# A change to a kernel

A Trainium2 kernel in raw Bass. Each change is traced through the code before it is run; then its result is given, and at the end why.

## The inputs

From the reference program:

~~~python
D_MODEL = 1024
BATCH = 1
SEQ = 256
DEPTH = 1
DEC_BATCH = 1
DEC_SEQ = 1024
PAST_LEN = 128
GRID_W = 64
HEAD_DIM = 64
N_Q_HEADS = 8
N_KV_HEADS = 2
ATTN_WIDTH = N_Q_HEADS * HEAD_DIM
KV_WIDTH = N_KV_HEADS * HEAD_DIM
Q_BLOCK = 128
ROPE_THETA = 10000.0
GLA_HEADS = 4
GLA_DK = 64
GLA_DV = 128
GLA_KW = GLA_HEADS * GLA_DK
GLA_VW = GLA_HEADS * GLA_DV
GLA_LOWRANK = 16
GLA_GATE_NORM = 16.0
GLA_CHUNK = 64
N_EXPERTS = 16
EXPERT_FF = 1024
EC_CAPACITY = 2
PLE_DIM = 256
NORM_EPS = 1e-6
IN_WIDTH = (ATTN_WIDTH + 2 * KV_WIDTH + 2 * GLA_KW + 2 * GLA_VW
            + 2 * GLA_LOWRANK + 2 * D_MODEL)
kernel_name = "hybrid_gqa_gla_ec_encoder"
_drawn_inputs = setup_inputs
def setup_inputs(seed: int = 0) -> dict:
    key = jax.random.key(seed)
    ks = jax.random.split(key, 32)
    f32 = jnp.float32
    nrm = lambda k, s, sc: jax.random.normal(k, s, f32) * sc
    gain = lambda k, s: 1.0 + 0.02 * jax.random.normal(k, s, f32)
    D = D_MODEL
    return {
        "x_prompt": nrm(ks[0], (BATCH, SEQ, D), 1.0),
        "x_sample": nrm(ks[1], (DEC_BATCH, DEC_SEQ, D), 1.0),
        "p_prompt": nrm(ks[2], (DEPTH, BATCH, SEQ, PLE_DIM), 1.0),
        "p_sample": nrm(ks[3], (DEPTH, DEC_BATCH, DEC_SEQ, PLE_DIM), 1.0),
        "g_mix": gain(ks[4], (DEPTH, D)),
        "w_in": nrm(ks[5], (DEPTH, D, IN_WIDTH), D ** -0.5),
        "q_norm": gain(ks[6], (DEPTH, HEAD_DIM)),
        "k_norm": gain(ks[7], (DEPTH, HEAD_DIM)),
        "w_af": nrm(ks[8], (DEPTH, GLA_LOWRANK, GLA_KW), GLA_LOWRANK ** -0.5),
        "b_af": nrm(ks[9], (DEPTH, GLA_KW), 0.1),
        "w_ab": nrm(ks[10], (DEPTH, GLA_LOWRANK, GLA_KW), GLA_LOWRANK ** -0.5),
        "b_ab": nrm(ks[11], (DEPTH, GLA_KW), 0.1),
        "gla_norm": gain(ks[12], (DEPTH, GLA_DV)),
        "w_attn_up": nrm(ks[13], (DEPTH, ATTN_WIDTH, D), ATTN_WIDTH ** -0.5),
        "w_gla_up": nrm(ks[14], (DEPTH, GLA_VW, D), GLA_VW ** -0.5),
        "w_out": nrm(ks[15], (DEPTH, D, D), D ** -0.5),
        "g_moe": gain(ks[16], (DEPTH, D)),
        "w_router": nrm(ks[17], (DEPTH, D, N_EXPERTS), D ** -0.5),
        "w_gate_e": nrm(ks[18], (DEPTH, N_EXPERTS, D, EXPERT_FF), D ** -0.5),
        "w_up_e": nrm(ks[19], (DEPTH, N_EXPERTS, D, EXPERT_FF), D ** -0.5),
        "w_down_e": nrm(ks[20], (DEPTH, N_EXPERTS, EXPERT_FF, D), EXPERT_FF ** -0.5),
        "g_ple": gain(ks[21], (DEPTH, D)),
        "w_ple_gate": nrm(ks[22], (DEPTH, D, D), D ** -0.5),
        "w_ple_proj": nrm(ks[23], (DEPTH, PLE_DIM, D), PLE_DIM ** -0.5),
        "g_final": gain(ks[24], (D,)),
    }
def setup_inputs(seed=0):
    import zlib
    import numpy as np
    out = dict(_drawn_inputs(seed))
    spreads = {}
    factors = {'g_mix': 3.544,
     'q_norm': 8.0,
     'k_norm': 8.0,
     'b_af': 4.315,
     'b_ab': 4.243,
     'gla_norm': 6.504,
     'g_moe': 3.565,
     'g_ple': 8.0,
     'g_final': 2.852}
    for name, (base, spread) in spreads.items():
        noise = np.random.default_rng([zlib.crc32(name.encode()), seed]).standard_normal(out[name].shape)
        drawn = base * np.exp(spread * noise) if base else spread * noise
        out[name] = __import__('jax').numpy.asarray(drawn.astype(out[name].dtype))
    for name, factor in factors.items():
        out[name] = (out[name] * factor).astype(out[name].dtype)
    return out
~~~

## The kernel

This version passes the check below. Parts that the changes do not touch are left out, as marked.

~~~python
from contextlib import ExitStack
import concourse.bass as bass
from concourse import mybir
ALU = mybir.AluOpType
ACT = mybir.ActivationFunctionType
F32 = mybir.dt.float32
F32R = mybir.dt.float32r
U32 = mybir.dt.uint32
I32 = mybir.dt.int32
AX = mybir.AxisListType
ds = bass.ds
P = 128
D = 1024
KT = D // P
N_SAMPLE, N_PROMPT = 1024, 256
T = N_SAMPLE + N_PROMPT
# ... lines 17 to 19 left out
HEADS, KV_HEADS, HD = 8, 2, 64
QKV_W = (HEADS + 2 * KV_HEADS) * HD
GLA_H, DK, DV, LORA, CHUNK = 4, 64, 128, 16, 64
# ... lines 23 to 25 left out
WB = 256
# ... lines 27 to 29 left out
MID_BLOCKS = 5
# ... lines 31 to 34 left out
E = 16
FF = 1024
CAP_S, CAP_P = 2 * N_SAMPLE // E, 2 * N_PROMPT // E
CAP = CAP_S + CAP_P
PLE = 256
CW = 256
# ... lines 41 to 44 left out
        self.sem, self.steps, self.at, self.i = sem, steps, 0, 0
    def turn(self, i):
        assert self.at in (0, self.steps), (self.at, self.steps)
        self.at, self.i = 0, i
    def step(self, ins):
        ins.then_inc(self.sem, 1)
        self.at += 1
# ... lines 52 to 56 left out
        self.nc, self.ctx, self.io = nc, ctx, io
        self.in_use, self.old = [], []
        self.ps = ctx.enter_context(nc.psum_tensor("ps", [P, 8, 512], F32))
        self.ident = ctx.enter_context(nc.sbuf_tensor("ident", [P, P], F32))
# ... lines 61 to 66 left out
    def bank(self, n, width=512):
# ... lines 68 to 71 left out
    def sems(self, name, n):
        return [self.sem(f"{name}{b}") for b in range(n)]
    def kept_sems(self, name, n):
        return [self.nc.alloc_semaphore(name=f"{name}{b}") for b in range(n)]
# ... lines 76 to 96 left out
class HeldWeights:
    def __init__(self, source):
        self.source = source.rearrange("(k p) n -> p k n", p=P)
        self.kt = self.source.shape[1]
    def place(self, core, mem, tag):
        self.hi, self.lo = (mem.enter_context(core.nc.sbuf_tensor(f"{tag}_{half}", [P, self.kt, D], F32R)) for half in ("hi", "lo"))
class Splitter:
    def __init__(self, core, tag, pieces):
        self.pieces = pieces
        self.loaded = core.kept_sems(f"{tag}_loaded", len(pieces))
        self.high_done, self.done = core.kept_sems(f"{tag}_split", 2)
    def load(self, eng, n):
        w, k, c, raw = self.pieces[n]
        eng.dma_start(raw, w.source[:, k, c]).then_inc(self.loaded[n], 16)
    def wait_piece(self, eng, n):
        eng.wait_ge(self.done, n + 1)
    def high(self, act, n):
        w, k, c, raw = self.pieces[n]
        act.wait_ge(self.loaded[n], 16)
        act.activation(w.hi[:, k, c], raw, ACT.Copy).then_inc(self.high_done, 1)
    def low(self, eng, n):
        w, k, c, raw = self.pieces[n]
        eng.wait_ge(self.high_done, n + 1)
        eng.tensor_tensor(w.lo[:, k, c], raw, w.hi[:, k, c].bitcast(F32), ALU.subtract).then_inc(self.done, 1)
    def wait(self, eng):
        eng.wait_ge(self.done, len(self.pieces))
def nth(first, i=0, per=0):
# ... lines 124 to 127 left out
        sb = lambda name, dt: [mem.enter_context(core.nc.sbuf_tensor(f"{name}{b}", [P, KT, WB], dt)) for b in range(2)]
        self.raw = mem.enter_context(core.nc.sbuf_tensor("w_raw", [P, KT, WB], F32))
        self.hi, self.lo = sb("w_hi", F32R), sb("w_lo", F32R)
        self.blocks = core.io["w_blk"]
        self.loaded, self.high_done, self.low_done, self.used = (core.kept_sems("w_" + x, 2) for x in "loaded high low used".split())
    def load(self, eng, block):
        n, b, use = block
        eng.wait_ge(self.low_done[1 - b], use + b)
        n = n if isinstance(n, int) else ds(n, 1)
        src = self.blocks[n:n + 1] if isinstance(n, int) else self.blocks[n]
        eng.dma_start(self.raw[:, :, :], src.rearrange("o p k c -> (o p) k c")).then_inc(self.loaded[b], 16)
    def high(self, act, block):
        _, b, use = block
        act.wait_ge(self.loaded[b], use * 16 + 16)
        act.wait_ge(self.used[b], use)
        act.activation(self.hi[b][:, :, :], self.raw[:, :, :], ACT.Copy).then_inc(self.high_done[b], 1)
    def low(self, eng, block):
        _, b, use = block
        eng.wait_ge(self.high_done[b], use + 1)
        eng.tensor_tensor(self.lo[b][:, :, :], self.raw[:, :, :], self.hi[b][:, :, :].bitcast(F32),
                          ALU.subtract).then_inc(self.low_done[b], 1)
    def ready(self, pe, block):
        _, b, use = block
        pe.wait_ge(self.low_done[b], use + 1)
def stage_norm_and_token_major(core, ah, al, ring):
    nc, io = core.nc, core.io
    with ExitStack() as mem:
        sb = lambda name, shape, dt=F32: mem.enter_context(nc.sbuf_tensor(name, shape, dt))
# ... lines 156 to 160 left out
        SLOTS = 5
# ... lines 162 to 172 left out
        done = core.sems("tm_done", SLOTS)
        read = core.sems("tm_read", SLOTS)
# ... lines 175 to 228 left out
            def turn(t):
                act.wait_ge(tr_done, t + 1)
                act.activation(ah[:, :, tokens(t)], turned, ACT.Copy).then_inc(hi_done, 1)
            def product(m):
                (n, t), s, use = order[m], m % SLOTS, m // SLOTS
                if t < NT - 1:
                    act.wait_ge(done[s], signals(m) + 1)
                else:
                    act.wait_ge(ring.used[n % 2], n // 2 + 1)
                act.wait_ge(stored[s], use * 16)
                act.activation(out[:, s, :], core.bank(s, WB), ACT.Copy).then_inc(read[s], 1)
# ... lines 240 to 255 left out
            def turn(t):
                dve.wait_ge(hi_done, t + 1)
                dve.tensor_tensor(al[:, :, tokens(t)], turned, ah[:, :, tokens(t)].bitcast(F32), ALU.subtract).then_inc(lo_done, 1)
# ... lines 259 to 261 left out
            def product(m):
                (n, t), s, use = order[m], m % SLOTS, m // SLOTS
                pool.wait_ge(read[s], use + 1)
                pool.dma_start(core.tm[n, t], out[:, s, :]).then_inc(stored[s], 16)
# ... lines 266 to 270 left out
            def turn(t):
                if t == 0:
                    pe.wait_ge(s_const, 32)
                pe.wait_ge(xn_done[t % 2], t // 2 + 1)
                pe.wait_ge(lo_done, t)
                for k in range(KT):
                    last = pe.transpose(turned[:, k, :], xn[:, t % 2, k * P:(k + 1) * P], core.ident[:, :])
                last.then_inc(tr_done, 1)
# ... lines 279 to 290 left out
    nc, io = core.nc, core.io
# ... lines 292 to 295 left out
        sb = lambda name, shape, dt=F32: mem.enter_context(nc.sbuf_tensor(name, shape, dt))
# ... lines 297 to 319 left out
        PASSES = (MID_BLOCKS - 1) // 2
# ... lines 321 to 448 left out
def stage_attention(core, ah, al, ring, qt, kt, v):
    nc = core.nc
    ROUNDS = KV_HEADS
    with core.stage_memory() as mem:
        sb = lambda name, shape, dt=F32: mem.enter_context(nc.sbuf_tensor(name, shape, dt))
        fm_out = sb("a_fm_out", [P, 2, T])
        qs = sb("a_qs", [P, 2, T])
        ks = sb("a_ks", [P, T])
# ... lines 457 to 460 left out
        at = sb("a_at", [P, T])
# ... lines 462 to 465 left out
        JB, CH = GATE_BLOCKS // ROUNDS, len(CHUNKS_512)
        groups = [(j, t, c) for j in range(JB) for t in range(2) for c in range(CH)]
# ... lines 468 to 490 left out
        g_done = core.sem("a_g_done")
# ... lines 492 to 684 left out
def stage_gla(core, split_up):
    nc, io = core.nc, core.io
    HP, NCH = GLA_HP, T // CHUNK
    SEAM = N_SAMPLE // CHUNK
    FLAT = HP * T
    with core.stage_memory() as mem:
        sb = lambda name, shape, dt=F32: mem.enter_context(nc.sbuf_tensor(name, shape, dt))
# ... lines 692 to 722 left out
        ps = core.ps
        TWOS = PAIRS // 2
        TWO = [(a, h) for a in range(2) for h in range(GLA_H)]
        slot = lambda bank, a, h: ps[:, bank, (2 * a + h // 2) * P:(2 * a + h // 2 + 1) * P]
# ... lines 727 to 731 left out
        S = {n: core.sem("g_s_" + n) for n in names.split()}
# ... lines 733 to 928 left out
            def gather(l, twos):
                for n in twos:
                    use = l * TWOS + n
                    dve.wait_ge(S["lvl_mm"], use + 1)
                    for par in range(2):
                        dve.copy_predicated(att[:, 2 * n:2 * n + 2, par::2, :],
                                            mask[:, l, :].unsqueeze(1).unsqueeze(1).broadcast_to((P, 2, 2, P)),
                                            spread(2 * (use % 2) + par)).then_inc(S["lvl_read"], 1)
# ... lines 937 to 1000 left out
        def _(pool):
# ... lines 1002 to 1012 left out
            first = chunks(bb)[:, :, 0:1].broadcast_to((P, HP * NCH, CHUNK))
# ... lines 1014 to 1021 left out
def stage_merge(core, top, w_up, split_up, early):
    nc, io = core.nc, core.io
    with core.stage_memory() as mem:
        sb = lambda name, shape, dt=F32: mem.enter_context(nc.sbuf_tensor(name, shape, dt))
# ... lines 1026 to 1028 left out
        split_up.pieces = [piece[:3] + (places[(0, 1, 2, 1)[n]],) for n, piece in enumerate(split_up.pieces)]
# ... lines 1030 to 1035 left out
        place = lambda n: places[n].rearrange("p k c -> p (k c)")
# ... lines 1037 to 1048 left out
        S = one("const first_x_in xh xl mlo gate")
        S["x_in"] = core.kept_sems("m_s_x_in", 1)[0]
        S2 = two("up prod sum mhi out x1 sq ms rt xn tr xt rt_mm nmax ex aff aff_tr aff_out")
# ... lines 1052 to 1055 left out
        ps = core.ps
# ... lines 1057 to 1060 left out
        FT = KT
# ... lines 1062 to 1092 left out
        def _(pool):
# ... lines 1094 to 1099 left out
            def store(c):
                for b in range(2):
                    rows = ds(c * CW + b * P, P)
# ... lines 1103 to 1123 left out
        def walk(split, up, tail, out, late, loop):
# ... lines 1125 to 1143 left out
        def _(pe):
            def split(c):
                pass
            def up(c, fts=range(FT)):
                pe.wait_ge(S["xl"], c + 1)
                for ft in fts:
# ... lines 1150 to 1152 left out
                    cols = slice(ft * P, (ft + 1) * P)
# ... lines 1154 to 1159 left out
            def out(c):
                split_out.wait(pe)
                for b in range(2):
# ... lines 1163 to 1165 left out
                    for n in range(2):
                        for k in range(KT):
                            rows, cols = slice(b * P, (b + 1) * P), slice(n * 512, (n + 1) * 512)
# ... lines 1169 to 1191 left out
        def _(act):
            def gate(c, ft):
# ... lines 1194 to 1196 left out
            def split(c):
# ... lines 1198 to 1241 left out
        def _(dve):
            def split(c):
                if isinstance(c, int) and c == 0:
                    split_up.low(dve, 0)
                dve.wait_ge(S["xh"], c + 1)
                dve.tensor_tensor(xl[:, :, :], x[:, :, :], xh[:, :, :].bitcast(F32), ALU.subtract).then_inc(S["xl"], 1)
                if first_pass(c):
                    split_up.low(dve, 1)
                    split_up.low(dve, 2)
# ... lines 1251 to 1267 left out
            def low(c, ft):
                b, use = ft % 2, c * (FT // 2) + ft // 2
                dve.wait_ge(S2["mhi"][b], use + 1)
                dve.tensor_tensor(ml[:, ft, :], gates[:, ft % GS, 0, :], mh[:, ft, :].bitcast(F32), ALU.subtract).then_inc(S["mlo"], 1)
# ... lines 1272 to 1305 left out
class TopK:
    def __init__(self, core, mem, aff):
        sb = lambda name, shape, dt=F32: mem.enter_context(core.nc.sbuf_tensor(name, shape, dt))
        self.core, self.aff = core, aff
        self.val = sb("t_val", [E, CAP])
        self.pos = sb("t_pos", [E, CAP], U32)
        self.chain = Chain(core.kept_sems("t_chain", 1)[0], 0)
        self.rounds = [(slice(0, N_SAMPLE), n) for n in range(0, CAP_S, 8)] + [(slice(N_SAMPLE, T), n) for n in range(CAP_S, CAP, 8)]
        self.at = 0
        self.tr_done, self.done = core.kept_sems("t_done", 2)
    def place_results(self, core, mem):
        sb = lambda name, shape, dt=F32: mem.enter_context(core.nc.sbuf_tensor(name, shape, dt))
        self.posf = sb("t_posf", [E, CAP])
        self.idx = (sb("idx_s", [CAP_S, E], U32), sb("idx_p", [CAP_P, E], U32))
        self.gate = (sb("gate_s", [CAP_S, E]), sb("gate_p", [CAP_P, E]))
# ... lines 1321 to 1327 left out
    def rest(self, dve):
        link = lambda ins: self.chain.link(dve, ins)
        val, pos, posf, ps = self.val, self.pos, self.posf, self.core.ps
# ... lines 1331 to 1337 left out
        dve.tensor_copy(self.gate[1][:, :], ps[0:CAP_P, 3, 0:E]).then_inc(self.done, 1)
        dve.wait_ge(self.done, 1)
    def tensor(self, pe):
        pe.wait_ge(self.chain.sem, 3 * (CAP // 8) + 2)
        i16, ps = self.core.ident[0:E, 0:E], self.core.ps
        pe.transpose(ps[:, 0, 0:E], self.posf[:, 0:CAP_S], i16)
# ... lines 1344 to 1399 stand in the diff
                pool.wait_ge(S["x_tr"], e * XG)
                for g, size, _ in groups:
                    pool.tensor_copy(at_get[g][:, :], idx[g][:, ds(e, 1)]).then_inc(S["get_ready"], 1)
                pool.wait_ge(S["get_ready"], e * 2 + 2)
                for g, size, _ in groups:
                    pool.nop(nofuse=True)
                    pool.indirect_dma_start(rows[g][:, :], None, core.xm, bass.IndirectOffsetOnAxis(ap=at_get[g][:, 0:1], axis=0)
                                            ).then_inc(S["rows_in"], 16)
            def add(e):
                pool.wait_ge(S["added"], e * 32)
# ... lines 1410 to 1558 stand in the diff
        x = sb("l_x", [P, 2, D])
        xn = sb("l_xn", [P, 2, D])
        g1, g2 = sb("l_gain", [P, D]), sb("l_gain_final", [P, D])
        p = sb("l_p", [P, 2, PLE])
        AT = KT + PT
        th, tl = sb("l_th", [P, 2, AT, P], F32R), sb("l_tl", [P, 2, AT, P], F32R)
# ... lines 1565 to 1570 stand in the diff
        c2 = [Chain(core.sem(f"l_chain_b{b}"), 1 + NEWTON) for b in range(2)]
        ps = core.ps
        tbanks = [range(0, 4), range(4, 8), range(8, AT)]
        H = NT // 2
        block = mem.enter_context(nc.Block())
        def walk(norm, turn, gate, proj, close, loop):
# ... lines 1577 to 1596 left out
        def _(sp):
            def load(i, b):
                rows = ds(i * 2 * P + b * P, P)
                sp.wait_ge(S2["res"][b], i)
                sp.wait_ge(S2["tr"][b], i)
                sp.dma_start(x[:, b, :], core.x_res[rows, :]).then_inc(S2["x_in"][b], 16)
                sp.dma_start(p[:, b, :], io["p"][rows, :]).then_inc(S2["x_in"][b], 16)
            def store(i, b):
# ... lines 1605 to 1610 stand in the diff
            with sp.Fori(0, H - 1) as i:
                for b in range(2):
                    load(i + 1, b)
# ... lines 1614 to 1619 left out
        def _(pe):
            def turn(i, b):
                pe.wait_ge(S2["xn"][b], i + 1)
                pe.wait_ge(S2["lo"][1 - b], i + b)
                for n, ks in enumerate(tbanks):
                    for k in ks:
                        src = xn[:, b, k * P:(k + 1) * P] if k < KT else p[:, b, (k - KT) * P:(k - KT + 1) * P]
                        last = pe.transpose(ps[:, n, (k - ks[0]) * P:(k - ks[0] + 1) * P], src, core.ident[:, :])
                last.then_inc(S2["tr"][b], 1)
            def product(b, first, w, bank):
                for half in range(2):
                    cols = slice(half * 512, (half + 1) * 512)
                    for k in range(w.kt):
                        last = split3(pe, ps[:, bank + half, :], (th[:, b, first + k, :], tl[:, b, first + k, :]),
                                      (w.hi[:, k, cols], w.lo[:, k, cols]), k == 0, k == w.kt - 1)
                return last
            def gate(i, b):
                pe.wait_ge(S2["lo"][b], i + 1)
# ... lines 1638 to 1643 stand in the diff
        @block.scalar
        def _(act):
            def norm(i, b):
                act.wait_ge(S2["x_in"][b], i * 32 + 32)
                act.activation(sig[:, b, :], x[:, b, :], ACT.Square, accum_out=st[:, b, 0:1]).then_inc(S2["sq"][b], 1)
                act.wait_ge(S2["ms"][b], i + 1)
                act.activation(st[:, b, 2:3], st[:, b, 1:2], ACT.Sqrt).then_inc(S2["rt"][b], 1)
            def turn(i, b):
                act.wait_ge(S2["tr"][b], i + 1)
                act.wait_ge(S2["proj"][b], i)
                for n, ks in enumerate(tbanks):
# ... lines 1655 to 1660 stand in the diff
                act.activation(sig[:, b, :].rearrange("p (a n) -> p a n", a=2), ps[:, 3:5, :], ACT.Sigmoid).then_inc(S2["sig"][b], 1)
            def close(i, b):
                act.wait_ge(S2["res"][b], i + 1)
                act.activation(sig[:, b, :], y[:, b, :], ACT.Square, accum_out=st[:, b, 4:5]).then_inc(S2["sq2"][b], 1)
# ... lines 1665 to 1668 left out
        def _(dve):
            dve.wait_ge(S["const"], 32)
            def rstd(i, b, chain, at, ms, rt, sq):
                s = lambda n: st[:, b, at + n:at + n + 1]
                dve.wait_ge(S2[sq][b], i + 1)
                dve.tensor_scalar(s(1), s(0), 1.0 / D, EPS, ALU.mult, ALU.add).then_inc(S2[ms][b], 1)
# ... lines 1675 to 1683 left out
            def turn(i, b):
                dve.wait_ge(S2["hi"][b], i + 1)
                for n, ks in enumerate(tbanks):
                    t = slice(ks[0], ks[0] + len(ks))
# ... lines 1688 to 1693 stand in the diff
                dve.wait_ge(S2["proj"][b], i + 1)
                dve.wait_ge(S2["out"][b], i * 16)
                dve.tensor_tensor(halves(y), halves(sig), ps[:, 5:7, :], ALU.mult).then_inc(S2["mul"][b], 1)
                dve.wait_ge(S2["mul"][b], i + 1)
                dve.tensor_tensor(y[:, b, :], y[:, b, :], x[:, b, :], ALU.add).then_inc(S2["res"][b], 1)
# ... lines 1699 to 1701 left out
def program(nc, io, stages=None):
    with ExitStack() as ctx:
        core = Core(nc, ctx, io)
# ... lines 1705 to 1715 left out
        with ExitStack() as tail_mem:
            aff_hidden = tail_mem.enter_context(nc.sbuf_tensor("aff_hidden", [P, T], F32))
            top = TopK(core, tail_mem, aff_hidden[0:E, :])
            with ExitStack() as early_mem:
                early = early_mem.enter_context(nc.sbuf_tensor("early", [P, KT, WB], F32))
                w_up = HeldWeights(io["w_up"])
                split_up = Splitter(core, "m_up", [(w_up, slice(0, KT), slice(c * WB, (c + 1) * WB), early[:, :, :])
                                                   for c in range(D // WB)])
                stage_gla(core, split_up)
# ... lines 1725 to 1734 stand in the diff
    out = {"ident": np.eye(P, dtype=np.float32)}
    out["x"] = np.concatenate([w["x_sample"][0], w["x_prompt"][0]])
    out["g_mix"] = w["g_mix"][0]
    for name in ("q_norm", "k_norm", "w_router", "w_gate_e", "w_up_e", "w_down_e", "w_out", "w_ple_gate", "w_ple_proj",
# ... lines 1739 to 1766 left out
    cols = np.concatenate([qkv, lv, lq_lk, lr, lora, pad, gates], axis=1)
    out["w_blk"] = np.ascontiguousarray(cols.reshape(KT, P, W_BLOCKS, WB).transpose(2, 1, 0, 3))
    return out
def kernel(**inputs):
# ... lines 1771 to 1775 left out
    io = {n[3:]: nc.dram_tensor(n, a.shape, mybir.dt.from_np(a.dtype), kind="ExternalInput").ap() for n, a in arrays.items()}
    io["out"] = nc.dram_tensor("out", (T, D), F32, kind="ExternalOutput").ap()
# ... lines 1778 to 1780 left out
~~~

## The check

Each version is built for the chip and then run in the instruction-level simulator with its race detector on. The run must end, and the outputs must be finite and agree with the reference within bounds. A version can fail by a data race, a semaphore race, a deadlock, NaN or inf, wrong values, a read of memory that it has not written, or a refusal by the build. The simulator fills memory that was never written with NaN and refuses most reads of bytes that still belong to an earlier tile. The race detector takes semaphore waits and drains, with what follows from them, as order. Queue order serves between TensorE's matmuls and transposes, except in the row-tile case below; on another engine it does not order a compute instruction's write after an earlier compute instruction's read, whatever the distance. It also counts as data races, when nothing orders them, two engines on one PSUM bank and 32-partition quadrant, reads included; two matmuls from different row tiles of one tiling mode into one bank and quadrant; and two Pool instructions in which different Q7 cores both read or both write the same 16 partitions, the cores being counted from each operand's start partition. A wait on an engine's compute instruction covers its earlier compute instructions. Most reads of SBUF or PSUM bytes last written under another tensor's name are refused, padding included.

## Change 1, to the kernel above

~~~diff
--- before.py
+++ after.py
@@ -1344,56 +1344,75 @@
         pe.transpose(ps[0:CAP_P, 1, 0:E], self.posf[:, CAP_S:CAP], i16)
         pe.transpose(ps[:, 2, 0:E], self.val[:, 0:CAP_S], i16)
         pe.transpose(ps[0:CAP_P, 3, 0:E], self.val[:, CAP_S:CAP], i16).then_inc(self.tr_done, 1)
-def stage_experts(core, top, spare, ahead, w_mem):
+def stage_experts(core, top, spare, w_ahead, w_mem):
     nc, io = core.nc, core.io
     FB = FF // WB
     FT, DT = FF // P, D // P
+    HL, HALF_N = 2 * CAP, 256
     groups = ((0, CAP_S, 0), (1, CAP_P, CAP_S))
-    for tag, w in zip(("w_ple_gate", "w_ple_proj"), ahead):
-        w.place(core, w_mem, tag)
+    w_ahead.place(core, w_mem, "w_ple_gate")
     with core.stage_memory() as mem:
         sb = lambda name, shape, dt=F32: mem.enter_context(nc.sbuf_tensor(name, shape, dt))
         top.place_results(core, mem)
         idx, gate = top.idx, top.gate
-        w_gu = [sb(f"e_w_gu{n}", [P, 2, KT, WB]) for n in range(FB)]
-        w_d = [sb(f"e_w_d{n}", [P, KT, WB]) for n in range(FB)]
+        RING, BLOCKS = 4, 3 * FB
+        PASSES = BLOCKS // RING
+        raw = [sb(f"e_raw{n}", [P, KT, WB]) for n in range(RING)]
+        w_hi = [sb(f"e_w_hi{n}", [P, KT, WB], F32R) for n in range(RING)]
+        w_lo = [sb(f"e_w_lo{n}", [P, KT, WB], F32R) for n in range(RING)]
         rows = [sb("e_rows_s", [CAP_S, D]), sb("e_rows_p", [CAP_P, D])]
-        x = sb("e_x", [P, KT, CAP])
-        h = spare[:, :].rearrange("p (k c) -> p k c", c=CAP)
-        sig = sb("e_sig", [P, 2, CAP])
+        x = sb("e_x", [P, KT, HL], F32R)
+        h = sb("e_h", [P, KT, HL], F32R)
         yt = sb("e_yt", [P, 2, CAP])
         y = [sb("e_y_s", [CAP_S, D]), sb("e_y_p", [CAP_P, D])]
         at_get = [sb("e_at_get_s", [CAP_S, 1], U32), sb("e_at_get_p", [CAP_P, 1], U32)]
         at_put = [sb("e_at_put_s", [CAP_S, 1], U32), sb("e_at_put_p", [CAP_P, 1], U32)]
-        gu_in, gu_used = core.sems("e_gu_in", FB), core.sems("e_gu_used", FB)
-        d_in, d_used = core.sems("e_d_in", FB), core.sems("e_d_used", FB)
-        names = "get_ready rows_in x_tr x_read put_ready added y_tr y_read"
+        g_sum, sig, u_sum, hidden = (spare[:, n * 2 * CAP:(n + 1) * 2 * CAP].rearrange("p (b c) -> p b c", b=2) for n in range(4))
+        loaded, high_done, low_done, used = (core.sems("e_w_" + n, RING) for n in "loaded high low used".split())
+        names = "get_ready x_tr x_hi x_lo put_ready y_tr y_read g_done u_done dn_done"
         S = {n: core.sem("e_s_" + n) for n in names.split()}
-        S2 = {n: core.sems("e_s_" + n, 2) for n in "gu sig silu hid dn dn_read".split()}
-        w_gate, w_proj = ahead
-        splitter = Splitter(core, "e_ahead", [(w_gate, slice(0, KT), slice(n * WB, (n + 1) * WB), w_d[n][:, :, :]) for n in range(FB)]
-                            + [(w_proj, slice(k, k + 1), slice(0, D), (rows, y)[k][0][:, :].rearrange("p (o c) -> p o c", o=1))
-                               for k in range(2)])
+        S["rows_in"], S["added"] = core.kept_sems("e_s_dma", 2)
+        S2 = {n: core.sems("e_s_" + n, 2) for n in "g_copy u_copy dn_copy g_sum u_sum sig silu hid h_hi h_lo dn_read".split()}
+        splitter = Splitter(core, "e_ahead", [(w_ahead, slice(0, KT), slice(n * WB, (n + 1) * WB), raw[n][:, :, :]) for n in range(RING)])
         ps = core.ps
+        X_BANK, Y_BANK, QUARTER = 6, 7, D // 4
         x_groups = ((0, range(0, 3)), (2, range(3, 6)), (4, range(6, 8)))
         XG = len(x_groups)
-        x_bank = lambda n: n % 2
-        UP_AT = 256
+        x_group_after = {at: n for n, (at, _) in enumerate(x_groups)}
+        PAIRS_W = BLOCKS // 2
+        block_use = lambda e, j: (j % RING, e * PASSES + j // RING)
         block = mem.enter_context(nc.Block())
+        def walk(split, hidden_pair, down_pair, loop):
+            def expert(e, more):
+                for q in range(PAIRS_W):
+                    nxt = (e, q + 1) if q + 1 < PAIRS_W else (e + 1, 0)
+                    step = (lambda n: split(nxt[0], 2 * nxt[1] + n)) if q + 1 < PAIRS_W or more else (lambda n: None)
+                    if q < FB:
+                        hidden_pair(e, q, step)
+                    else:
+                        down_pair(e, q - FB, step, more)
+            split(0, 0)
+            split(0, 1)
+            with loop(0, E - 1) as e:
+                expert(e, True)
+            expert(E - 1, False)
         @block.sync
         def _(sp):
-            cols = lambda w, e, n: w[ds(e, 1), :, n * WB:(n + 1) * WB].rearrange("o (k p) c -> (o p) k c", p=P)
-            for n in range(len(splitter.pieces)):
+            for n in range(RING):
                 splitter.load(sp, n)
+            splitter.wait(sp)
             with sp.Fori(0, E) as e:
-                for n in range(FB):
-                    sp.wait_ge(gu_used[n], e)
-                    for m, w in enumerate(("w_gate_e", "w_up_e")):
-                        sp.dma_start(w_gu[n][:, m, :, :], cols(io[w], e, n)).then_inc(gu_in[n], 16)
-                splitter.wait(sp)
-                for n in range(FB):
-                    sp.wait_ge(d_used[n], e)
-                    sp.dma_start(w_d[n][:, :, :], cols(io["w_down_e"], e, n)).then_inc(d_in[n], 16)
+                for j in range(BLOCKS):
+                    slot, use = block_use(e, j)
+                    w, n = (("w_gate_e", "w_up_e")[j % 2], j // 2) if j < 2 * FB else ("w_down_e", j - 2 * FB)
+                    sp.wait_ge(low_done[slot], use)
+                    sp.dma_start(raw[slot][:, :, :], io[w][ds(e, 1), :, n * WB:(n + 1) * WB].rearrange("o (k p) c -> (o p) k c", p=P)
+                                 ).then_inc(loaded[slot], 16)
+        def split_low(eng, e, j):
+            slot, use = block_use(e, j)
+            eng.wait_ge(high_done[slot], use + 1)
+            eng.tensor_tensor(w_lo[slot][:, :, :], raw[slot][:, :, :], w_hi[slot][:, :, :].bitcast(F32),
+                              ALU.subtract).then_inc(low_done[slot], 1)
         @block.gpsimd
         def _(pool):
             def gather(e):
@@ -1410,149 +1429,219 @@
                 for g, size, _ in groups:
                     pool.tensor_copy(at_put[g][:, :], idx[g][:, ds(e, 1)]).then_inc(S["put_ready"], 1)
                 pool.wait_ge(S["put_ready"], e * 2 + 2)
-                pool.wait_ge(S["y_read"], e * 4 + 4)
+                pool.wait_ge(S["y_read"], e * 8 + 8)
                 for g, size, _ in groups:
                     pool.nop(nofuse=True)
                     pool.indirect_dma_start(core.x_res, bass.IndirectOffsetOnAxis(ap=at_put[g][:, 0:1], axis=0), y[g][:, :], None,
                                             compute_op=ALU.add).then_inc(S["added"], 16)
             core.clear_old(pool)
-            for n in range(len(splitter.pieces)):
+            for n in range(RING):
                 splitter.low(pool, n)
-            splitter.wait(pool)
+            def lows(e, first, last):
+                for j in range(first, last, 2):
+                    split_low(pool, e, j)
+            split_low(pool, 0, 1)
             pool.wait_ge(top.done, 1)
             gather(0)
-            with pool.Fori(0, E - 1) as e:
+            lows(0, 3, 6)
+            gather(1)
+            lows(0, 7, BLOCKS)
+            with pool.Fori(1, E - 1) as e:
+                lows(e, 1, 4)
+                add(e - 1)
+                lows(e, 5, 6)
                 gather(e + 1)
-                add(e)
+                lows(e, 7, BLOCKS)
+            lows(E - 1, 1, 4)
+            add(E - 2)
+            lows(E - 1, 5, BLOCKS)
             add(E - 1)
             pool.wait_ge(S["added"], 32 * E)
         @block.tensor
         def _(pe):
             top.tensor(pe)
+            def product(bank, slot, cols, src, before=lambda k: None):
+                for k in range(KT):
+                    before(k)
+                    high = (ps[:, bank, 0:HL], w_hi[slot][:, k, cols], src[:, k, :])
+                    low = (ps[:, bank, 0:HALF_N], w_lo[slot][:, k, cols], src[:, k, 0:HALF_N])
+                    for out, w, r in (high, low) if k == 0 else (low, high):
+                        last = pe.matmul(out, w, r, start=(k == 0 and w is high[1]), stop=(k == KT - 1 and w is high[1]))
+                return last
             def turn(e, n):
                 pe.wait_ge(S["rows_in"], e * 32 + 32)
-                pe.wait_ge(S["x_read"], e * XG + max(n - 1, 0) if n < 2 else e * XG + 1)
-                for k in x_groups[n][1]:
+                pe.wait_ge(S["x_lo"], e * XG + n)
+                ks = x_groups[n][1]
+                for k in ks:
                     for g, size, first in groups:
-                        o = (k - x_groups[n][1][0]) * CAP + first
-                        last = pe.transpose(ps[:, x_bank(n), o:o + size], rows[g][:, k * P:(k + 1) * P], core.ident[0:size, 0:size])
+                        o = (k - ks[0]) * CAP + first
+                        last = pe.transpose(ps[:, X_BANK, o:o + size], rows[g][:, k * P:(k + 1) * P], core.ident[0:size, 0:size])
                 last.then_inc(S["x_tr"], 1)
-            def gate_up(e):
-                pe.wait_ge(S["x_read"], e * XG + XG)
-                for ft in range(FT):
-                    b, n = ft % 2, ft // 2
-                    if b == 0:
-                        pe.wait_ge(gu_in[n], e * 32 + 32)
-                    pe.wait_ge(S2["hid"][b], e * (FT // 2) + ft // 2)
-                    cols = slice((ft % 2) * P, (ft % 2 + 1) * P)
-                    for m, at in ((0, 0), (1, UP_AT)):
-                        for k in range(KT):
-                            last = pe.matmul(ps[:, 3 + b, at:at + CAP], w_gu[n][:, m, k, cols], x[:, k, :], start=(k == 0),
-                                             stop=(k == KT - 1))
-                    last.then_inc(S2["gu"][b], 1) if b == 0 else last.then_inc(gu_used[n], 1)
+            def hidden_pair(e, q, step):
+                if q == 0:
+                    pe.wait_ge(S["x_lo"], e * XG + XG)
+                for half in range(2):
+                    ft = 2 * q + half
+                    for m, (done, read) in enumerate((("g_done", "g_sum"), ("u_done", "u_sum"))):
+                        slot, use = block_use(e, 2 * q + m)
+                        if half == 0:
+                            pe.wait_ge(low_done[slot], use + 1)
+                        pe.wait_ge(S2[read][half], e * (FT // 2) + q)
+                        last = product(2 * m + half, slot, slice(half * P, (half + 1) * P), x)
+                        last.then_inc(used[slot] if half else S[done], 1)
             def turn_back(e, dt):
-                b = dt % 2
-                pe.wait_ge(S2["dn_read"][b], e * (DT // 2) + dt // 2 + 1)
-                half, o = dt // 4, (dt % 4) * P
-                if dt % 4 == 0:
-                    pe.wait_ge(S["y_read"], e * 4 + half * 2)
-                pe.transpose(ps[:, 2, o:o + P], yt[:, b, 0:CAP_S], core.ident[:, :])
-                last = pe.transpose(ps[0:CAP_P, 5, o:o + P], yt[:, b, CAP_S:CAP], core.ident[:, :])
-                if dt % 4 == 3:
+                pe.wait_ge(S2["dn_read"][dt % 2], e * (DT // 2) + dt // 2 + 1)
+                if dt % 2 == 0:
+                    pe.wait_ge(S["y_read"], e * 8 + dt)
+                o = (dt % 2) * P
+                pe.transpose(ps[:, Y_BANK, o:o + P], yt[:, dt % 2, 0:CAP_S], core.ident[:, :])
+                last = pe.transpose(ps[0:CAP_P, Y_BANK, QUARTER + o:QUARTER + o + P], yt[:, dt % 2, CAP_S:CAP], core.ident[:, :])
+                if dt % 2:
                     last.then_inc(S["y_tr"], 1)
-            def down(e, then):
-                for dt in range(DT):
-                    b, n = dt % 2, dt // 2
-                    if b == 0:
-                        pe.wait_ge(d_in[n], e * 16 + 16)
-                    pe.wait_ge(S2["dn_read"][b], e * (DT // 2) + dt // 2)
-                    for k in range(KT):
-                        if dt == 0 and k >= KT - 2:
-                            pe.wait_ge(S2["hid"][k % 2], e * (FT // 2) + FT // 2)
-                        last = pe.matmul(ps[:, 6 + b, 0:CAP], w_d[n][:, k, b * P:(b + 1) * P], h[:, k, :], start=(k == 0),
-                                         stop=(k == KT - 1))
-                    last.then_inc(S2["dn"][b], 1) if b == 0 else last.then_inc(d_used[n], 1)
-                    then(dt)
+            def down_pair(e, q, step, more):
+                for dt in range(4 * q, 4 * q + 4):
+                    half = dt % 2
+                    slot, use = block_use(e, 2 * FB + dt // 2)
+                    if half == 0:
+                        pe.wait_ge(low_done[slot], use + 1)
+                    pe.wait_ge(S2["dn_read"][half], e * (DT // 2) + dt // 2)
+                    def before(k):
+                        if dt == 0:
+                            if k == 0:
+                                for b in range(2):
+                                    pe.wait_ge(S2["h_lo"][b], e * (FT // 2) + FT // 2 - 1)
+                            if k >= KT - 2:
+                                pe.wait_ge(S2["h_lo"][k % 2], e * (FT // 2) + FT // 2)
+                    last = product(4 + half, slot, slice(half * P, (half + 1) * P), h, before)
+                    last.then_inc(used[slot] if half else S["dn_done"], 1)
+                    if more and dt in x_group_after:
+                        turn(e + 1, x_group_after[dt])
                     if dt:
                         turn_back(e, dt - 1)
-                turn_back(e, DT - 1)
-            def turn_next(e):
-                def after(dt):
-                    for n, (at, _) in enumerate(x_groups):
-                        if dt == at:
-                            turn(e + 1, n)
-                return after
+                if q == 1:
+                    turn_back(e, DT - 1)
             pe.wait_ge(top.done, 1)
             for n in range(XG):
                 turn(0, n)
-            with pe.Fori(0, E - 1) as e:
-                gate_up(e)
-                down(e, turn_next(e))
-            gate_up(E - 1)
-            down(E - 1, lambda dt: None)
-        def gu_done(eng, e, ft):
-            if ft % 2 == 0:
-                eng.wait_ge(S2["gu"][0], e * (FT // 2) + ft // 2 + 1)
+            walk(lambda e, j: None, hidden_pair, down_pair, pe.Fori)
+        def part_done(eng, e, j, half, even):
+            slot, use = block_use(e, j)
+            if half:
+                eng.wait_ge(used[slot], use + 1)
             else:
-                eng.wait_ge(gu_used[ft // 2], e + 1)
+                eng.wait_ge(S[even], e * FB + (j // 2 if j < 2 * FB else j - 2 * FB) + 1)
         @block.scalar
         def _(act):
-            for n in range(len(splitter.pieces)):
+            for n in range(RING):
                 splitter.high(act, n)
+            def split(e, j):
+                slot, use = block_use(e, j)
+                act.wait_ge(loaded[slot], use * 16 + 16)
+                act.wait_ge(used[slot], use)
+                act.activation(w_hi[slot][:, :, :], raw[slot][:, :, :], ACT.Copy).then_inc(high_done[slot], 1)
             def read_turned(e, n):
                 ks = x_groups[n][1]
                 act.wait_ge(S["x_tr"], e * XG + n + 1)
-                act.activation(x[:, ks[0]:ks[0] + len(ks), :], ps[:, x_bank(n), 0:len(ks) * CAP].rearrange("p (k c) -> p k c", c=CAP),
-                               ACT.Copy).then_inc(S["x_read"], 1)
-            def hidden(e):
-                for ft in range(FT):
-                    b = ft % 2
-                    gu_done(act, e, ft)
-                    act.wait_ge(S2["hid"][b], e * (FT // 2) + ft // 2)
-                    act.activation(sig[:, b, :], ps[:, 3 + b, 0:CAP], ACT.Sigmoid).then_inc(S2["sig"][b], 1)
-            def down(e, then):
-                for dt in range(DT):
-                    b = dt % 2
-                    if b == 0:
-                        act.wait_ge(S2["dn"][0], e * (DT // 2) + dt // 2 + 1)
-                    else:
-                        act.wait_ge(d_used[dt // 2], e + 1)
-                    act.activation(yt[:, b, :], ps[:, 6 + b, 0:CAP], ACT.Copy).then_inc(S2["dn_read"][b], 1)
-                    then(dt)
-            def read_next(e):
-                def after(dt):
-                    for n, (at, _) in enumerate(x_groups):
-                        if dt == at:
-                            read_turned(e + 1, n)
-                return after
+                act.activation(x[:, ks[0]:ks[0] + len(ks), 0:CAP], ps[:, X_BANK, 0:len(ks) * CAP].rearrange("p (k c) -> p k c", c=CAP),
+                               ACT.Copy).then_inc(S["x_hi"], 1)
+            def copy_half(out, bank):
+                return act.activation(out, ps[:, bank, CAP:HL], ACT.Copy)
+            def high_of(e, ft):
+                act.wait_ge(S2["hid"][ft % 2], e * (FT // 2) + ft // 2 + 1)
+                if ft == 0:
+                    act.wait_ge(used[FB - 1], e * PASSES)
+                act.activation(h[:, ft, 0:CAP], hidden[:, ft % 2, :], ACT.Copy).then_inc(S2["h_hi"][ft % 2], 1)
+            def hidden_pair(e, q, step):
+                for half in range(2):
+                    ft = 2 * q + half
+                    use = e * (FT // 2) + q
+                    part_done(act, e, 2 * q, half, "g_done")
+                    act.wait_ge(S2["hid"][half], use)
+                    copy_half(g_sum[:, half, :], half).then_inc(S2["g_copy"][half], 1)
+                    if ft:
+                        high_of(e, ft - 1)
+                    act.wait_ge(S2["g_sum"][half], use + 1)
+                    act.activation(sig[:, half, :], g_sum[:, half, :], ACT.Sigmoid).then_inc(S2["sig"][half], 1)
+                    step(half)
+                    part_done(act, e, 2 * q + 1, half, "u_done")
+                    copy_half(u_sum[:, half, :], 2 + half).then_inc(S2["u_copy"][half], 1)
+                if q == FB - 1:
+                    high_of(e, FT - 1)
+            def down_pair(e, q, step, more):
+                for dt in range(4 * q, 4 * q + 4):
+                    part_done(act, e, 2 * FB + dt // 2, dt % 2, "dn_done")
+                    copy_half(yt[:, dt % 2, :], 4 + dt % 2).then_inc(S2["dn_copy"][dt % 2], 1)
+                    if dt % 4 < 2:
+                        step(dt % 4)
+                    if more and dt in x_group_after:
+                        read_turned(e + 1, x_group_after[dt])
             for n in range(XG):
                 read_turned(0, n)
-            with act.Fori(0, E - 1) as e:
-                hidden(e)
-                down(e, read_next(e))
-            hidden(E - 1)
-            down(E - 1, lambda dt: None)
+            walk(split, hidden_pair, down_pair, act.Fori)
         @block.vector
         def _(dve):
             top.rest(dve)
             splitter.wait(dve)
-            with dve.Fori(0, E) as e:
-                for ft in range(FT):
-                    b = ft % 2
-                    dve.wait_ge(S2["sig"][b], e * (FT // 2) + ft // 2 + 1)
-                    dve.tensor_tensor(sig[:, b, :], ps[:, 3 + b, 0:CAP], sig[:, b, :], ALU.mult).then_inc(S2["silu"][b], 1)
-                    dve.wait_ge(S2["silu"][b], e * (FT // 2) + ft // 2 + 1)
-                    if ft == 0:
-                        dve.wait_ge(d_used[FB - 1], e)
-                    dve.tensor_tensor(h[:, ft, :], ps[:, 3 + b, UP_AT:UP_AT + CAP], sig[:, b, :], ALU.mult).then_inc(S2["hid"][b], 1)
-                dve.wait_ge(S["added"], e * 32)
-                for half in range(2):
-                    dve.wait_ge(S["y_tr"], e * 2 + half + 1)
-                    for g, size, _ in groups:
-                        dve.tensor_scalar(y[g][:, half * 512:(half + 1) * 512], ps[0:size, (2, 5)[g], :], gate[g][:, ds(e, 1)], None,
-                                          ALU.mult).then_inc(S["y_read"], 1)
-def stage_ple(core, w_gate, w_proj):
+            def split(e, j):
+                if j % 2 == 0:
+                    split_low(dve, e, j)
+            def read_turned(e, n):
+                ks = x_groups[n][1]
+                dve.wait_ge(S["x_hi"], e * XG + n + 1)
+                to = slice(ks[0], ks[0] + len(ks))
+                dve.tensor_tensor(x[:, to, CAP:HL], ps[:, X_BANK, 0:len(ks) * CAP].rearrange("p (k c) -> p k c", c=CAP),
+                                  x[:, to, 0:CAP].bitcast(F32), ALU.subtract).then_inc(S["x_lo"], 1)
+            def low_of(e, ft):
+                dve.wait_ge(S2["h_hi"][ft % 2], e * (FT // 2) + ft // 2 + 1)
+                dve.tensor_tensor(h[:, ft, CAP:HL], hidden[:, ft % 2, :], h[:, ft, 0:CAP].bitcast(F32), ALU.subtract
+                                  ).then_inc(S2["h_lo"][ft % 2], 1)
+            def add_halves(out, bank):
+                return dve.tensor_tensor(out, ps[:, bank, 0:CAP], out, ALU.add)
+            def hidden_pair(e, q, step):
+                for b in range(2):
+                    ft, use = 2 * q + b, e * (FT // 2) + q
+                    dve.wait_ge(S2["g_copy"][b], use + 1)
+                    add_halves(g_sum[:, b, :], b).then_inc(S2["g_sum"][b], 1)
+                    if ft:
+                        low_of(e, ft - 1)
+                    dve.wait_ge(S2["sig"][b], use + 1)
+                    dve.tensor_tensor(sig[:, b, :], g_sum[:, b, :], sig[:, b, :], ALU.mult).then_inc(S2["silu"][b], 1)
+                    dve.wait_ge(S2["u_copy"][b], use + 1)
+                    add_halves(u_sum[:, b, :], 2 + b).then_inc(S2["u_sum"][b], 1)
+                    dve.wait_ge(S2["silu"][b], use + 1)
+                    dve.wait_ge(S2["u_sum"][b], use + 1)
+                    dve.wait_ge(S2["h_lo"][b], use)
+                    dve.tensor_tensor(hidden[:, b, :], u_sum[:, b, :], sig[:, b, :], ALU.mult).then_inc(S2["hid"][b], 1)
+                    step(b)
+                if q == FB - 1:
+                    low_of(e, FT - 1)
+            def scale_back(e, quarter):
+                dve.wait_ge(S["y_tr"], e * 4 + quarter + 1)
+                for g, size, _ in groups:
+                    dve.tensor_scalar(y[g][:, quarter * QUARTER:(quarter + 1) * QUARTER],
+                                      ps[0:size, Y_BANK, g * QUARTER:(g + 1) * QUARTER], gate[g][:, ds(e, 1) if not isinstance(e, int) else slice(e, e + 1)],
+                                      None, ALU.mult).then_inc(S["y_read"], 1)
+            def down_pair(e, q, step, more):
+                if q == 0:
+                    dve.wait_ge(S["added"], e * 32)
+                for dt in range(4 * q, 4 * q + 4):
+                    b = dt % 2
+                    dve.wait_ge(S2["dn_copy"][b], e * (DT // 2) + dt // 2 + 1)
+                    add_halves(yt[:, b, :], 4 + b).then_inc(S2["dn_read"][b], 1)
+                    if dt % 4 < 2:
+                        step(dt % 4)
+                    if more and dt in x_group_after:
+                        read_turned(e + 1, x_group_after[dt])
+                    if dt >= 3 and dt % 2:
+                        scale_back(e, (dt - 3) // 2)
+                if q == 1:
+                    scale_back(e, 3)
+            for n in range(XG):
+                read_turned(0, n)
+            walk(split, hidden_pair, down_pair, dve.Fori)
+def stage_ple(core, w_gate):
     nc, io = core.nc, core.io
+    w_proj = HeldWeights(io["w_ple_proj"])
     PT = PLE // P
     with ExitStack() as mem:
         sb = lambda name, shape, dt=F32: mem.enter_context(nc.sbuf_tensor(name, shape, dt))
@@ -1565,6 +1654,8 @@
         sig = sb("l_sig", [P, 2, D])
         y = sb("l_y", [P, 2, D])
         st = sb("l_stat", [P, 2, 8])
+        w_proj.place(core, mem, "w_ple_proj")
+        split_proj = Splitter(core, "l_proj", [(w_proj, slice(0, PT), slice(0, D), y[:, :, :])])
         S = {"const": core.sem("l_s_const")}
         S2 = {n: core.sems("l_s_" + n, 2) for n in "x_in sq ms rt xn tr hi lo gate proj sig mul res sq2 ms2 rt2 y out".split()}
         c1 = [Chain(core.sem(f"l_chain_a{b}"), 1 + NEWTON) for b in range(2)]
@@ -1605,6 +1696,7 @@
                 sp.wait_ge(S2["y"][b], i + 1)
                 sp.dma_start(io["out"][ds(i * 2 * P + b * P, P), :], y[:, b, :]).then_inc(S2["out"][b], 16)
             load(0, 0)
+            split_proj.load(sp, 0)
             sp.dma_start(g1[:, :], io["g_ple"].partition_broadcast(P)).then_inc(S["const"], 16)
             load(0, 1)
             sp.dma_start(g2[:, :], io["g_final"].partition_broadcast(P)).then_inc(S["const"], 16)
@@ -1638,6 +1730,7 @@
                 pe.wait_ge(S2["sig"][1 - b], i + b)
                 product(b, 0, w_gate, 3).then_inc(S2["gate"][b], 1)
             def proj(i, b):
+                split_proj.wait(pe)
                 pe.wait_ge(S2["mul"][1 - b], i + b)
                 product(b, KT, w_proj, 5).then_inc(S2["proj"][b], 1)
             walk(skip, turn, gate, proj, skip, pe.Fori)
@@ -1655,6 +1748,8 @@
                     ins = act.activation(th[:, b, ks[0]:ks[0] + len(ks), :],
                                          ps[:, n, 0:len(ks) * P].rearrange("p (k c) -> p k c", c=P), ACT.Copy)
                 ins.then_inc(S2["hi"][b], 1)
+                if isinstance(i, int) and (i, b) == (0, 0):
+                    split_proj.high(act, 0)
             def gate(i, b):
                 act.wait_ge(S2["gate"][b], i + 1)
                 act.wait_ge(S2["rt"][b], i + 1)
@@ -1688,6 +1783,8 @@
                     ins = dve.tensor_tensor(tl[:, b, t, :], ps[:, n, 0:len(ks) * P].rearrange("p (k c) -> p k c", c=P),
                                             th[:, b, t, :].bitcast(F32), ALU.subtract)
                 ins.then_inc(S2["lo"][b], 1)
+                if isinstance(i, int) and (i, b) == (0, 0):
+                    split_proj.low(dve, 0)
             def close(i, b):
                 halves = lambda a: a[:, b, :].rearrange("p (a n) -> p a n", a=2)
                 dve.wait_ge(S2["sig"][b], i + 1)
@@ -1725,10 +1822,10 @@
                 core.release_old()
                 stage_merge(core, top, w_up, split_up, early)
                 core.release_old()
-            ahead = HeldWeights(io["w_ple_gate"]), HeldWeights(io["w_ple_proj"])
-            stage_experts(core, top, aff_hidden, ahead, tail_mem)
+            w_ple_gate = HeldWeights(io["w_ple_gate"])
+            stage_experts(core, top, aff_hidden, w_ple_gate, tail_mem)
             core.release_old()
-            stage_ple(core, *ahead)
+            stage_ple(core, w_ple_gate)
 def host_inputs(**a):
     import numpy as np
     w = {k: np.asarray(v) for k, v in a.items()}
~~~

### Trace

1. Hunks in order.
 - `stage_experts`: takes one `w_ahead`. A 4-slot ring `raw`/`w_hi`/`w_lo` replaces `w_gu`/`w_d`. `x` and `h` become F32R of width HL = 320, and `g_sum, sig, u_sum, hidden` are cut from `spare`. New semaphores: `loaded/high_done/low_done/used` per slot, `x_hi`, `x_lo`, `g_done` and others; `rows_in` and `added` become kept.
 - `walk`, the sync loads and `split_low` are new.
 - Pool: `add` waits 8 `y_read` per expert; `lows` are placed between gathers and adds.
 - PE: split products into banks 0 to 5, X in bank 6, Y in bank 7.
 - Act and DVE: new hi/lo split, half copies and additions.
 - `stage_ple`: `w_proj` is placed and split locally through `y`.
 - `program`: passes one held weight.

2. Space. Old: `w_gu` 4 x 16384 + `w_d` 4 x 8192 = 98304 B. New ring: 12 x 8192 = 98304 B. `x` goes from 5120 to 10240 and `h` adds 10240; `sig` drops 1280, and `w_ple_proj` hi/lo (16384) leaves this stage. Net is 98304 + 5120 + 10240 - 1280 - 16384 - 98304 = -2304 B, so the stage shrinks. In `stage_ple` the 16384 B return under local memory, the same sum as before. The four `spare` pieces take 4 x 320 = 1280 = T columns. In range.

3. PSUM shapes and flags. CAP = 128 + 32 = 160, so a product covers 320 of 512 columns in one bank. At k = 0 the order is (high, low), with `start` on the high matmul covering all 320 columns; low then adds into 0:256. At k = 7 high comes last with `stop`. Does low's reach into columns 160:256 spoil values? It adds w_lo times the low half, a legitimate term of the exact product. X groups take at most 3 x 160 = 480 columns. Y uses 0:256 and 256:512. All fit.

4. Ring arithmetic. BLOCKS = 12, PASSES = 3, slot = j % 4. For e = 0: j = 0 is slot 0 use 0, j = 7 is slot 3 use 1, j = 11 is slot 3 use 2. Expert 15, j = 11 is use 47. Sync waits `low_done[slot] >= use` before reloading `raw`; the low waits for the high, so both readers are finished. `act.wait_ge(used[slot], use)` guards `w_hi`, and `w_lo` through `high_done`. Even j lows are on DVE and odd on Pool; slot parity equals j parity, so each `low_done` has one incrementing engine. The preload waits `splitter.wait(sp)` for 4 lows before the first ring load. No race here.

5. PE products, middle trip e = 3, q = 2. Before bank 0 is rewritten, `S2["g_sum"][0] >= 14`, incremented by DVE after it waited on Act's `g_copy`. Act's and DVE's reads of that bank are both finished. The u banks work alike with `u_sum`; banks 4 and 5 with `dn_read`. Could Act's copy into `yt[b]` for dt + 2 overtake the transpose of dt? Product dt + 2 is issued after `turn_back(e, dt)`, and a wait on the later PE instruction covers the earlier one. Closed.

6. Y bank. `turn_back` at dt = 2 waits `y_read >= e * 8 + 2`, both groups of quarter 0. DVE's `scale_back` waits `y_tr >= e * 4 + quarter + 1`. Four `y_tr` and eight `y_read` per expert match `add`'s `e * 8 + 8`.

7. `h` and `hidden`. `high_of(e, 0)` waits `used[3] >= 3e`, which is block 11 of the previous expert, the last reader of `h`. DVE writes `hidden[:, b]` after `h_lo[b] >= use`, which follows Act's read through `h_hi`. Closed.

8. Startup, Pool side. After `clear_old` and four splitter lows, the order is:
 `split_low(pool, 0, 1)`
 `pool.wait_ge(top.done, 1)`
 `gather(0)`.
 `block_use(0, 1)` = (1, 0), so the first line performs `eng.wait_ge(high_done[slot], use + 1)`, that is `high_done[1] >= 1`. Who supplies that? Only Act's `split`: `act.activation(w_hi[slot]...).then_inc(high_done[slot], 1)`. The Splitter's own `high_done` is a different semaphore, `e_ahead_split0`, so its four increments do not count.

9. Startup, Act side. Where is `split(0, 1)` issued? It is inside `walk`, which is called as `walk(split, hidden_pair, down_pair, act.Fori)` after
 `for n in range(XG): read_turned(0, n)`.
 `read_turned(0, 0)` does `act.wait_ge(S["x_tr"], 1)`. So Act reaches no ring split before all three X groups of expert 0 have been transposed.

10. Startup, PE side. `x_tr` is incremented only by `turn`. `turn(0, 0)` begins with `pe.wait_ge(S["rows_in"], 32)`. `rows_in` receives its two 16s only from `gather(0)`'s indirect DMAs on Pool. Those stand behind Pool's `split_low(pool, 0, 1)`.

11. Does anything break the cycle? Kept `rows_in` starts at 0 and no other printed line increments it. Could `x_tr` or `high_done[1]` start nonzero? Both come from `core.sem`/`core.sems` and have one source each in this stage. Pool issues in program order, and its wait precedes `gather(0)`. The cycle is: Pool waits `high_done[1]` from Act; Act waits `x_tr` from PE; PE waits `rows_in` from Pool's gather. It closes on every schedule, at expert 0.

12. Later Pool order, for completeness. In iteration e: lows 1 and 3, `add(e - 1)`, low 5, `gather(e + 1)`, then lows 7, 9, 11. DVE's `added >= e * 32` before down of e is met by `add(e - 1)`, and `turn(e + 1)` by `gather(e + 1)`. No second cycle there; the fault is in the prologue only.

13. `stage_ple`. `y` as staging: DVE's `split_proj.low` comes before its first `close`, which writes `y`, and PE's `split_proj.wait` precedes `proj`. No fault is seen in the printed lines.

14. Weighing. Space, banks, ring uses and steady-state counts hold. The prologue wait in step 8 cannot be satisfied on any schedule, and no earlier race or illegal operand was found. The expected result is a hang of Pool, Act and PE at the start of the experts stage, with DVE and sync stalling behind them.

Verdict before the run: it deadlocks (chance of passing: 3 in 100).

### Result

The version deadlocked.

~~~text
DeadlockException: Deadlock detected!
simulate(): machine quiescent with 13 timeline(s) still parked — deadlock:
  Core 0: PE waits for PL, PL waits for ACT, ACT waits for PE.
  The program has branches, so an instruction said to be still to come may never run.
  Core 0: PE is stuck at I-10219 (EventSemaphore, just before kernel.py:1478): e_s_dma0 (Sem201) is 0 and must be >= 32. PL I-10060 (DMACopy, kernel.py:1425) would add 16, but comes 6 instructions after I-10051, where PL is stuck; 5 more instructions would add to it.
  Core 0: PL is stuck at I-10051 (TensorTensor, kernel.py:1414): e_w_high1 (Sem169) is 0 and must be >= 1. ACT I-11234 (Activation, kernel.py:1541) would add 1, bu
~~~

## Trying a fix

Steps 8 to 10 found this fault: PL waits for `e_w_high1` >= 1 at the prologue's low of block 1, and PE for `e_s_dma0`, which is `rows_in`, >= 32. The printed message is cut within PL's line. The repair must put `gather(0)` before that low.

~~~diff
--- before.py
+++ after.py
@@ -1441,8 +1441,7 @@
                 for j in range(first, last, 2):
                     split_low(pool, e, j)
-            split_low(pool, 0, 1)
             pool.wait_ge(top.done, 1)
             gather(0)
-            lows(0, 3, 6)
+            lows(0, 1, 6)
             gather(1)
             lows(0, 7, BLOCKS)
~~~

`gather(0)` now needs only `top.done`, so `rows_in`, `x_tr` and then Act's `split(0, 1)` follow. `lows(0, 1, 6)` covers blocks 1, 3 and 5, so every count stays and no memory is added. Pool's `gather(1)` still precedes `turn(1, 0)`. The remaining risk is a race or wrong value that the hang hid, or a left-out `walk` in `stage_ple` that never calls `turn` with plain 0. Chance of passing: 84 in 100.

The patched version passed the check.

The pass confirms the cycle and the patched order in the simulator; it was not run on a chip. The patch cures the fault, but block 1's low now waits behind `top.done`. "needs only `top.done`" is false: four `splitter.low` calls still precede `gather(0)`. "must put" is false: Act could issue `split(0, 1)` before `read_turned`. The forecast guessed at `stage_ple`'s left-out `walk`.

## Why change 1 failed

The rule that decides comes from the code: each engine issues in program order, so a wait placed before `gather(0)` must not depend on anything that needs that gather. Before the change, Pool waited ahead of `gather(0)` for the splitter's own counts, whose high halves Act issued before `read_turned`. A chip would be harmed too: the semaphore waits are the kernel's own, and the Trainium skill's page on debugging hangs gives an unsatisfiable set of semaphore waits as a usual cause.

The trace in hindsight. The trace's forecast of a deadlock was right, and steps 8 to 10 decided it.

Step 11 takes zero starting values for `x_tr` and `high_done[1]` from `core.sem` and `core.sems`, whose underlying `sem` body is left out, and for `rows_in` from `kept_sems`; the message confirms 0 for `rows_in` and `high_done[1]`. Step 13 rests on the left-out `walk` of `stage_ple` for the order of `split_proj.low` and the first `close`. The deadlocked run did not get that far; the patched version keeps those lines and passes. Its pass also supports step 12's steady-state order, which the patch leaves as it was.

To carry over. When a change puts a wait on another engine's work ahead of a prologue gather, follow each engine's prologue in program order and check that the awaited increment does not depend on that gather, whether by its own waits or by earlier waits on its engine.
